# A change to a kernel

A Trainium2 kernel in Tile for eight cores. Each change is traced through the code before it is run; then its result is given, and at the end why.

## The reference

~~~python
import math
import jax, jax.numpy as jnp
from jax import lax
import numpy as np
D_MODEL = 1024
BATCH = 1
SEQ = 1024
DEPTH = 1
N_MIXERS = 2
N_CONV_LAYERS = (DEPTH + N_MIXERS - 1) // N_MIXERS
N_ATTN_LAYERS = DEPTH // N_MIXERS
CONV_KERNEL = 31
CONV_EXPAND = 2
HEAD_DIM = 128
HEADS_PER_GROUP = D_MODEL // HEAD_DIM
DILATED_GROUPS = ((128, 1), (512, 4), (2048, 16))
N_GROUPS = len(DILATED_GROUPS)
N_TOTAL_HEADS = N_GROUPS * HEADS_PER_GROUP
GROUP_WIDTH = HEADS_PER_GROUP * HEAD_DIM
QKV_WIDTH = N_GROUPS * 3 * GROUP_WIDTH
BLOCK = 128
ALIBI_MAX = 8.0
D_FF = 2816
FFN_KERNEL = 3
EPS = 1e-6
kernel_name = "hybrid_conformer_dilated_attn_convffn"
def rmsnorm(x, g):
    xf = x.astype(jnp.float32)
    y = xf * lax.rsqrt(jnp.mean(xf * xf, axis=-1, keepdims=True) + EPS)
    return (y * g.astype(jnp.float32)).astype(x.dtype)
def layernorm(x, g, b):
    xf = x.astype(jnp.float32)
    mu = jnp.mean(xf, axis=-1, keepdims=True)
    var = jnp.mean(jnp.square(xf - mu), axis=-1, keepdims=True)
    y = (xf - mu) * lax.rsqrt(var + EPS)
    return (y * g.astype(jnp.float32) + b.astype(jnp.float32)).astype(x.dtype)
def causal_dwconv(x, w, b):
    k, c = w.shape
    y = lax.conv_general_dilated(
        x, w.astype(x.dtype)[:, None, :], window_strides=(1,), padding=[(k - 1, 0)],
        dimension_numbers=("NWC", "WIO", "NWC"), feature_group_count=c)
    return y + b.astype(x.dtype)
def conformer_conv_module(h, w_in, b_in, dw, dw_b, ln_g, ln_b, w_out, b_out):
    u = h @ w_in + b_in
    a, g = jnp.split(u, 2, axis=-1)
    u = a * jax.nn.sigmoid(g)
    u = causal_dwconv(u, dw, dw_b)
    u = jax.nn.silu(layernorm(u, ln_g, ln_b))
    return u @ w_out + b_out
def dilated_branch(q, k, v, slopes, window, dilation):
    b, s, h, dh = q.shape
    n_back = window // dilation
    L = s // dilation
    nb = -(-L // BLOCK)
    Lp = nb * BLOCK
    n = b * dilation
    def to_sub(t):
        t = t.reshape(b, L, dilation, h, dh).transpose(0, 2, 1, 3, 4).reshape(n, L, h, dh)
        return jnp.pad(t, ((0, 0), (0, Lp - L), (0, 0), (0, 0)))
    def windows(t):
        t = jnp.pad(t, ((0, 0), (BLOCK, 0), (0, 0), (0, 0))).reshape(n, nb + 1, BLOCK, h, dh)
        return jnp.concatenate([t[:, :-1], t[:, 1:]], axis=2)
    qb = to_sub(q).reshape(n, nb, BLOCK, h, dh).astype(jnp.float32)
    kw = windows(to_sub(k)).astype(jnp.float32)
    vw = windows(to_sub(v)).astype(jnp.float32)
    scores = jnp.einsum("nbqhd,nbkhd->nbhqk", qb, kw) * (dh ** -0.5)
    qi = jnp.arange(BLOCK)[:, None]
    ki = jnp.arange(2 * BLOCK)[None, :]
    delta = qi + BLOCK - ki
    key_idx = jnp.arange(nb)[:, None, None] * BLOCK + ki[None] - BLOCK
    valid = (delta >= 0)[None] & (delta <= n_back)[None] & (key_idx >= 0)
    bias = -slopes.astype(jnp.float32)[:, None, None] * (delta * dilation).astype(jnp.float32)[None]
    scores = jnp.where(valid[None, :, None], scores + bias[None, None], -1e30)
    m = jnp.max(scores, axis=-1, keepdims=True)
    p = jnp.exp(scores - m)
    den = jnp.sum(p, axis=-1)
    lse = (m[..., 0] + jnp.log(den)).transpose(0, 1, 3, 2)
    o = jnp.einsum("nbhqk,nbkhd->nbqhd", p, vw) / den.transpose(0, 1, 3, 2)[..., None]
    o = o.reshape(n, Lp, h, dh)[:, :L].reshape(b, dilation, L, h, dh)
    o = o.transpose(0, 2, 1, 3, 4).reshape(b, s, h, dh)
    lse = lse.reshape(n, Lp, h)[:, :L].reshape(b, dilation, L, h)
    lse = lse.transpose(0, 2, 1, 3).reshape(b, s, h)
    return o, lse
def dilated_attention_mixer(h, w_qkv, q_norm, k_norm, w_out):
    b, s, _ = h.shape
    qkv = (h @ w_qkv).reshape(b, s, N_GROUPS, 3, HEADS_PER_GROUP, HEAD_DIM)
    slopes = jnp.asarray(
        2.0 ** (-ALIBI_MAX * (np.arange(N_TOTAL_HEADS, dtype=np.float32) + 1.0) / N_TOTAL_HEADS),
        dtype=jnp.float32).reshape(N_GROUPS, HEADS_PER_GROUP)
    qn = q_norm.reshape(N_GROUPS, HEADS_PER_GROUP, HEAD_DIM)
    kn = k_norm.reshape(N_GROUPS, HEADS_PER_GROUP, HEAD_DIM)
    outs, lses = [], []
    for g, (window, dilation) in enumerate(DILATED_GROUPS):
        q = rmsnorm(qkv[:, :, g, 0], qn[g])
        k = rmsnorm(qkv[:, :, g, 1], kn[g])
        o, lse = dilated_branch(q, k, qkv[:, :, g, 2], slopes[g], window, dilation)
        outs.append(o)
        lses.append(lse)
    wts = jax.nn.softmax(jnp.stack(lses, axis=0), axis=0)
    o = jnp.sum(wts[..., None] * jnp.stack(outs, axis=0), axis=0)
    return o.astype(h.dtype).reshape(b, s, GROUP_WIDTH) @ w_out
def conv_ffn(h, w_up, dw, dw_b, w_down):
    u = causal_dwconv(h @ w_up, dw, dw_b)
    g, v = jnp.split(u, 2, axis=-1)
    return (jax.nn.silu(g) * v) @ w_down
def setup_float32(seed: int = 0) -> dict:
    key = jax.random.key(0)
    ks = jax.random.split(key, 24)
    f32 = jnp.float32
    nrm = lambda k, shape, scale: jax.random.normal(k, shape, f32) * scale
    D, Lc, La = D_MODEL, N_CONV_LAYERS, N_ATTN_LAYERS
    return {
        "x": jax.random.normal(ks[0], (BATCH, SEQ, D), f32),
        "norm_mix": 1.0 + nrm(ks[1], (DEPTH, D), 0.02),
        "norm_ffn": 1.0 + nrm(ks[2], (DEPTH, D), 0.02),
        "cm_w_in": nrm(ks[3], (Lc, D, CONV_EXPAND * D), D ** -0.5),
        "cm_b_in": nrm(ks[4], (Lc, CONV_EXPAND * D), 0.02),
        "cm_dw": nrm(ks[5], (Lc, CONV_KERNEL, D), CONV_KERNEL ** -0.5),
        "cm_dw_b": nrm(ks[6], (Lc, D), 0.02),
        "cm_ln_g": 1.0 + nrm(ks[7], (Lc, D), 0.02),
        "cm_ln_b": nrm(ks[8], (Lc, D), 0.02),
        "cm_w_out": nrm(ks[9], (Lc, D, D), D ** -0.5),
        "cm_b_out": nrm(ks[10], (Lc, D), 0.02),
        "at_w_qkv": nrm(ks[11], (La, D, QKV_WIDTH), D ** -0.5),
        "at_q_norm": 1.0 + nrm(ks[12], (La, N_TOTAL_HEADS, HEAD_DIM), 0.02),
        "at_k_norm": 1.0 + nrm(ks[13], (La, N_TOTAL_HEADS, HEAD_DIM), 0.02),
        "at_w_out": nrm(ks[14], (La, GROUP_WIDTH, D), GROUP_WIDTH ** -0.5),
        "ff_w_up": nrm(ks[15], (DEPTH, D, 2 * D_FF), D ** -0.5),
        "ff_dw": nrm(ks[16], (DEPTH, FFN_KERNEL, 2 * D_FF), FFN_KERNEL ** -0.5),
        "ff_dw_b": nrm(ks[17], (DEPTH, 2 * D_FF), 0.02),
        "ff_w_down": nrm(ks[18], (DEPTH, D_FF, D), D_FF ** -0.5),
    }
def reference_float32(x, norm_mix, norm_ffn, cm_w_in, cm_b_in, cm_dw, cm_dw_b, cm_ln_g, cm_ln_b,
              cm_w_out, cm_b_out, at_w_qkv, at_q_norm, at_k_norm, at_w_out,
              ff_w_up, ff_dw, ff_dw_b, ff_w_down):
    for i in range(DEPTH):
        h = rmsnorm(x, norm_mix[i])
        j = i // N_MIXERS
        if i % N_MIXERS == 0:
            y = conformer_conv_module(h, cm_w_in[j], cm_b_in[j], cm_dw[j], cm_dw_b[j],
                                      cm_ln_g[j], cm_ln_b[j], cm_w_out[j], cm_b_out[j])
        else:
            y = dilated_attention_mixer(h, at_w_qkv[j], at_q_norm[j], at_k_norm[j], at_w_out[j])
        x = x + y
        x = x + conv_ffn(rmsnorm(x, norm_ffn[i]), ff_w_up[i], ff_dw[i], ff_dw_b[i], ff_w_down[i])
    return x
_drawn_inputs = setup_float32
def setup_float32(seed=0):
    import zlib
    import numpy as np
    out = dict(_drawn_inputs(seed))
    spreads = {}
    factors = {'norm_mix': 4.163,
     'norm_ffn': 4.129,
     'cm_b_in': 4.276,
     'cm_ln_g': 4.179,
     'cm_ln_b': 5.058,
     'cm_b_out': 3.004,
     'ff_dw_b': 4.381,
     'cm_dw_b': 5.21}
    for name, (base, spread) in spreads.items():
        noise = np.random.default_rng([zlib.crc32(name.encode()), seed]).standard_normal(out[name].shape)
        drawn = base * np.exp(spread * noise) if base else spread * noise
        out[name] = __import__('jax').numpy.asarray(drawn.astype(out[name].dtype))
    for name, factor in factors.items():
        out[name] = (out[name] * factor).astype(out[name].dtype)
    return out
def setup_inputs():
    return {k: jnp.asarray(v).astype(jnp.bfloat16) for k, v in setup_float32(0).items()}
def reference(**inputs):
    out = reference_float32(**{k: v.astype(jnp.float32) for k, v in inputs.items()})
    return jax.tree.map(lambda v: v.astype(jnp.bfloat16), out)
~~~

## The kernel

This version passes the check below.

~~~python
from contextlib import ExitStack
import ml_dtypes
import numpy as np
from concourse import bass, mybir
from concourse.libnrt import PhysicalAddress
from concourse.replica_groups import get_dma_mask_from_physical, logical_to_physical_core_id
BF = mybir.dt.bfloat16
F32 = mybir.dt.float32
AF = mybir.ActivationFunctionType
ALU = mybir.AluOpType
ET = mybir.EngineType
EPS = 1e-6
D = 1024
WARM = (6, 3, 3, 0, 2, 3, 2)
NB = 11
SYNC = mybir.DependencyInfo(mybir.DependencyClass.Sync, mybir.DependencyReason.DATA)
def input_shard_spec():
    return {
        "x": (None, ("core_a", "core_b"), None),
        "cm_dw": (None, None, "hbm"),
        "cm_dw_b": (None, "hbm"),
    }
def kernel(tc, ins, outs):
    nc = tc.nc
    x = ins["x"][0]
    out = outs[0][0]
    w_in = ins["cm_w_in"][0].rearrange("(k p) f -> p k f", p=128)
    w_out = ins["cm_w_out"][0].rearrange("(k p) f -> p k f", p=128)
    w_up = ins["ff_w_up"][0].rearrange("(k p) f -> p k f", p=128)
    w_down = ins["ff_w_down"][0].rearrange("(k p) f -> p k f", p=128)
    si = np.tile(np.eye(32), (4, 1))
    odd = (np.arange(128) // 32 % 2)[:, None]
    cst_np = np.concatenate([np.eye(128), si, si * (1 - odd), si * odd], axis=1).astype(ml_dtypes.bfloat16)
    cst_d = nc.inline_tensor(cst_np, name="cst")
    with ExitStack() as es:
        sb = es.enter_context(tc.sbuf_pool(name="sb", bufs=1))
        pp = es.enter_context(tc.psum_pool(name="pp", bufs=4))
        early = tc.sbuf_pool(name="early", bufs=1)
        se = early.__enter__()
        late = []
        def T(shape, dt, name):
            pool = sb
            if name in ("X2", "AA", "HF", "LN", "LZ", "Y"):
                pool = late[0]
            elif name in ("WI", "HT", "DG", "SG", "PT4", "junk", "junk2", "DWR", "DWT", "RB", "GL0", "GL1", "GL2", "GL3"):
                pool = se
            return pool.tile(shape, dt, name=name)
        def PA(dt=F32, n=512):
            return pp.tile([128, n], dt, name="pa", tag="A")
        def PB(dt=F32, n=512):
            return pp.tile([128, n], dt, name="pb", tag="B")
        U = T([128, 4, 296], BF, "U")
        UT = T([128, 8, 128], BF, "UT")
        B2 = T([128, 2, 8, 128], BF, "B2")
        HO, HP = B2[:, 0, :, :], B2[:, 1, :, :]
        HQ = T([128, 8, 260], BF, "HQ")
        HALO = T([128, 8, 2], BF, "HALO")
        A2 = T([128, NB, 128], BF, "A2")
        G = T([128, 4, 8, 256], BF, "G")
        es.enter_context(tc.manual_schedule(engines={ET.PE, ET.DVE, ET.Activation, ET.Pool, ET.SP}))
        X = T([128, 2, D], BF, "X")
        for s in range(2):
            nc.sync.dma_start(out=X[:, s, :], in_=x[s * 128:(s + 1) * 128, :])
        cst = T([128, 224], BF, "cst_sb")
        nc.scalar.dma_start(out=cst[:], in_=cst_d[:, :])
        ident, SI = cst[:, 0:128], cst[:, 128:160]
        SE = [cst[:, 160:192], cst[:, 192:224]]
        PRG = T([8, 128], BF, "PRG")
        PRB = T([12, 128], BF, "PRB")
        PR = T([112, 128], BF, "PR")
        DWR = T([128, 128], BF, "DWR")
        nc.vector.memset(DWR[:], 0.0)
        nc.vector.memset(U[:, :, 288:296], 0.0)
        nc.gpsimd.dma_start(out=PRG[:], in_=ins["norm_mix"][0].rearrange("(k p) -> k p", p=128))
        nc.gpsimd.dma_start(out=DWR[0:124, :], in_=ins["cm_dw"][0].rearrange("k (b p) -> (k b) p", p=128))
        dummy = T([128, 512], BF, "dummy")
        nc.vector.memset(dummy[:], 0.0)
        st = T([128, 8], F32, "st")
        nc.vector.memset(st[:], 1.0)
        ones = T([1, 128], BF, "ones")
        nc.vector.memset(ones[:], 1.0)
        oned = T([128, 128], BF, "oned")
        nc.vector.memset(oned[:], 1.0 / 1024)
        onef = T([128, 128], BF, "onef")
        nc.vector.memset(onef[:], 1.0)
        mhalf = T([128, 4], F32, "mhalf")
        nc.vector.memset(mhalf[:], -0.5)
        ZU = T([128, 32], BF, "ZU")
        nc.vector.memset(ZU[:], 0.0)
        HX = T([128, 8, 2], BF, "HX")
        ZH = T([128, 8, 2], BF, "ZH")
        nc.vector.memset(ZH[:], 0.0)
        tj = T([128, 2], F32, "tj")
        nc.scalar.activation(tj[:, 0:1], st[:, 0:1], AF.Sigmoid)
        h = nc.sync.partition_id() % 2
        vh = nc.vector.partition_id() % 2
        bi = ins["cm_b_in"][0]
        ROW = T([1, 1024], BF, "ROW")
        fdw = ins["ff_dw"][0]
        fdb = ins["ff_dw_b"][0]
        small = []
        for v in range(2):
            small.append((PRB[4 * v:4 * v + 4, :], bi[bass.ds(h * 512 + v * 1024, 512)].rearrange("(k p) -> k p", p=128)))
        small.append((PRB[8:12, :], ins["cm_dw_b"][0].rearrange("(k p) -> k p", p=128)))
        small.append((ROW[:, 0:1024], ins["cm_b_out"][0:1, :]))
        for i, nm in enumerate(("cm_ln_g", "cm_ln_b")):
            for o in range(2):
                hh = h if o == 0 else 1 - h
                small.append((PR[8 * i + 4 * o:8 * i + 4 * o + 4, :], ins[nm][0, bass.ds(hh * 512, 512)].rearrange("(k p) -> k p", p=128)))
        small.append((PR[16:24, :], ins["norm_ffn"][0].rearrange("(k p) -> k p", p=128)))
        for gv in range(2):
            for k in range(3):
                r0 = 24 + gv * 33 + k * 11
                small.append((PR[r0:r0 + 11, :], fdw[k, bass.ds(h * 1408 + gv * 2816, 1408)].rearrange("(b p) -> b p", p=128)))
            r0 = 90 + gv * 11
            small.append((PR[r0:r0 + 11, :], fdb[bass.ds(h * 1408 + gv * 2816, 1408)].rearrange("(b p) -> b p", p=128)))
        def small_loads(n):
            for _ in range(min(n, len(small))):
                dst, src = small.pop(0)
                nc.sync.dma_start(out=dst, in_=src)
        WI = T([128, 8, 2, 512], BF, "WI")
        for c in range(2):
            for gv in (1, 0):
                nc.sync.dma_start(out=WI[:, :, gv, c * 256:(c + 1) * 256], in_=w_in[:, :, bass.ds(h * 512 + gv * 1024 + c * 256, 256)])
                small_loads(3 if gv == 1 and c == 0 else 1)
        hist = []
        def load(dst, src, gate=None):
            i = nc.sync.dma_start(out=dst, in_=src).ins
            if len(hist) >= 2:
                tc.add_manual_dep(i, hist[-2].name, SYNC, reason="throttle")
            if gate is not None:
                tc.add_manual_dep(i, gate.name, SYNC, reason="gate")
            hist.append(i)
        WO = T([128, 8, D], BF, "WO")
        WU = T([128, 8, 2, 1408], BF, "WU")
        WD = T([128, 22, D], BF, "WD")
        wo_pieces = []
        for o in range(2):
            for j in range(2):
                hh = h if o == 0 else 1 - h
                k0 = 4 * o + 2 * j
                wo_pieces.append((WO[:, k0:k0 + 2, :], w_out[:, bass.ds(hh * 4 + 2 * j, 2), :]))
        wu_pieces = []
        for lo, n in ((0, 256), (256, 256), (512, 256), (768, 256), (1024, 384)):
            for gv in range(2):
                wu_pieces.append((WU[:, :, gv, lo:lo + n], w_up[:, :, bass.ds(h * 1408 + gv * 2816 + lo, n)]))
        wd_pieces = []
        for c in range(4):
            for o in range(2):
                hh = h if o == 0 else 1 - h
                wd_pieces.append((WD[:, o * NB:(o + 1) * NB, c * 256:(c + 1) * 256], w_down[:, bass.ds(hh * NB, NB), c * 256:(c + 1) * 256]))
        pieces = wo_pieces + wu_pieces + wd_pieces
        for p_ in pieces[:4]:
            load(*p_)
            small_loads(4)
        def warm(n, cols=512, P=PB):
            w_ = P()
            for _ in range(n):
                nc.tensor.matmul(w_[:, 0:cols], lhsT=dummy[:, 0:128], rhs=dummy[:, 0:cols], start=True, stop=True)
        with tc.collective(
            replica_groups=[list(range(8))],
            shared_outs=[U[:], UT[:], HP, HALO[:], A2[:], G[:]],
            sems=20,
        ) as cc:
            sem_i = [0]
            def next_sem():
                sem_i[0] += 1
                return cc.sems[sem_i[0] - 1]
            def send(arm, rank, dst, src, sem, eight=False):
                base = arm.logical - arm.logical % 8
                pp_ = logical_to_physical_core_id(base + rank, arm.node_id_4)
                pa = PhysicalAddress.from_phys(pp_, node_id=arm.node_id_4)
                mask = get_dma_mask_from_physical(arm.pa.phys, pp_)
                if eight:
                    bits = [e for e in range(16) if mask >> e & 1][-8:]
                    mask = sum(1 << e for e in bits)
                    assert len(bits) == 8
                else:
                    assert mask == 0xFFFF, hex(mask)
                cc.remote_dma(dst, src, remote_sem=sem, pid=pa.pnc, routing_id=pa.rid, dma_engine_mask=mask)
            def rsqrt(dst, src, n=1):
                nc.gpsimd.tensor_tensor(out=dst, in0=src, in1=mhalf[:, 0:n], op=ALU.pow)
            warm(WARM[0])
            junk = T([128, 512], BF, "junk")
            junk2 = T([128, 512], BF, "junk2")
            r1 = T([128, 4], F32, "r1")
            vv = T([128, 4], F32, "vv")
            dg = [T([128, 128], BF, f"dg{s}") for s in range(2)]
            sq = T([128, 4], F32, "sq")
            def sumsq(s):
                nc.scalar.activation(junk[:], X[:, s, 512:1024], AF.Square, scale=1 / 32.0, accum_out=sq[:, 2 * s:2 * s + 1])
                nc.vector.scalar_tensor_tensor(out=junk2[:], in0=X[:, s, 0:512], scalar=1 / 1024.0, in1=X[:, s, 0:512], op0=ALU.mult, op1=ALU.mult, accum_out=sq[:, 2 * s + 1:2 * s + 2])
            def var(s):
                nc.vector.scalar_tensor_tensor(out=vv[:, s:s + 1], in0=sq[:, 2 * s + 1:2 * s + 2], scalar=EPS, in1=sq[:, 2 * s:2 * s + 1], op0=ALU.add, op1=ALU.add)
            ptp = PB(BF, 1024)
            nc.tensor.transpose(ptp[:, 0:8], PRG[:], ident[0:8, 0:8])
            pt = [PA() for _ in range(4)]
            for s in range(2):
                sumsq(s)
                var(s)
                for k in range(8):
                    o = (k % 2) * 256 + s * 128
                    nc.tensor.matmul(pt[k // 2][:, o:o + 128], lhsT=X[:, s, k * 128:(k + 1) * 128], rhs=ident, start=True, stop=True)
            ptd = PB(BF, 1024)
            nc.tensor.transpose(ptd[:, 0:128], DWR[:], ident)
            rsqrt(r1[:, 0:2], vv[:, 0:2], 2)
            warm(WARM[6])
            PC0 = T([128, 20], F32, "PC0")
            nc.vector.tensor_copy(PC0[:, 0:8], ptp[:, 0:8])
            DWT = T([128, 128], BF, "DWT")
            HT = T([128, 8, 256], BF, "HT")
            for k in range(8):
                src = pt[k // 2][:, (k % 2) * 256:(k % 2) * 256 + 256]
                if k in (2, 3, 6, 7):
                    nc.scalar.activation(HT[:, k, :], src, AF.Copy, scale=PC0[:, k:k + 1])
                else:
                    nc.vector.tensor_scalar(HT[:, k, :], src, PC0[:, k:k + 1], None, ALU.mult)
                if k == 2:
                    nc.scalar.copy(DWT[:], ptd[:, 0:128])
                for s in range(2 if k == 1 else 0):
                    nc.vector.tensor_scalar(dg[s][:], ident, r1[:, s:s + 1], None, ALU.mult)
            XO = T([128, D], BF, "XO")
            dwt = DWT[:].rearrange("p (c e s b) -> p c s e b", c=2, e=2, s=8)
            DG = T([128, 4, 2, 8, 2, 32], BF, "DG")
            def diag(b, cs=(0, 1)):
                for c in cs:
                    nc.gpsimd.tensor_tensor(
                        out=DG[:, b, c, :, :, :],
                        in0=dwt[:, c, :, :, b].unsqueeze(3).to_broadcast([128, 8, 2, 32]),
                        in1=SI.unsqueeze(1).unsqueeze(1).to_broadcast([128, 8, 2, 32]), op=ALU.mult)
            SG = T([128, 4, 256], BF, "SG")
            PT4 = T([128, 4, 4, 264], BF, "PT4")
            CT = T([128, 2, 4, 128], BF, "CT")
            SQ = T([128, 8, 128], BF, "SQ")
            korder = (0, 2, 1, 3, 4, 6, 5, 7)
            RB = T([128, 256], BF, "RB")
            GL = [T([128, 256], BF, f"GL{i}") for i in range(4)]
            pa_ = {}
            def mm8(b, gv):
                p = PB()
                for i, k in enumerate(korder):
                    nc.tensor.matmul(p[:, 0:256], lhsT=WI[:, k, gv, b * 128:(b + 1) * 128], rhs=HT[:, k, :], start=(i == 0), stop=(i == 7))
                return p
            def gate_mm(b):
                pa_[b, 1] = mm8(b, 1)
            def gate(b):
                nc.vector.tensor_tensor(out=GL[b % 2][:], in0=pa_[b, 1][:, 0:256], in1=RB[:], op=ALU.mult)
                nc.scalar.activation(SG[:, b, :], GL[b % 2][:], AF.Sigmoid, bias=PC0[:, 12 + b:13 + b])
            def val(b):
                p = mm8(b, 0)
                nc.vector.tensor_tensor(out=GL[2 + b % 2][:], in0=p[:, 0:256], in1=RB[:], op=ALU.mult)
                return nc.vector.scalar_tensor_tensor(out=U[:, b, 32:288], in0=GL[2 + b % 2][:], scalar=PC0[:, 8 + b:9 + b], in1=SG[:, b, :], op0=ALU.add, op1=ALU.mult).ins
            def halo(b):
                sem = next_sem()
                for arm in tc.SwitchCoreId([ET.Pool], n=128):
                    r = arm.logical % 8
                    src = U[:, b, 258:288] if r < 6 else ZU[:, 0:30]
                    send(arm, (r + 2) % 8, U[:, b, 2:32], src, sem, eight=True)
                return sem
            last_cs, last_pt, last_own = [None], [None], [None]
            def conv(b, sem, P):
                cc.wait_inc(sem, 8, acquire=[U[:, b, 2:32]])
                banks = [P() for _ in range(4)]
                for s in range(8):
                    for i in range(4):
                        for c in range(2):
                            k = 16 * c + s
                            nc.tensor.matmul(
                                banks[i][64 * c:64 * c + 64, 0:264],
                                lhsT=DG[32 * i:32 * i + 32, b, c, s, :, :].rearrange("p e m -> p (e m)"),
                                rhs=U[32 * i:32 * i + 32, b, k + 2:k + 266],
                                start=(s == 0), stop=(s == 7),
                                tile_position=(32 * i, 64 * c), skip_group_check=True)
                for i in range(4):
                    if i % 2 == 0:
                        nc.scalar.copy(PT4[:, b, i, :], banks[i][:, 0:264])
                    else:
                        last_pt[0] = nc.vector.tensor_copy(PT4[:, b, i, :], banks[i][:, 0:264]).ins
            def combine(b, P):
                for s in range(2):
                    c = P()
                    for e in range(2):
                        for i in range(4):
                            t0 = s * 128 + 8 * e
                            nc.tensor.matmul(c[32 * i:32 * i + 32, 0:128], lhsT=SE[e], rhs=PT4[:, b, i, t0:t0 + 128], start=(e == 0), stop=(e == 1), tile_position=(0, 32 * i), skip_group_check=True)
                    if s == 0:
                        nc.scalar.activation(CT[:, s, b, :], c[:, 0:128], AF.Identity, bias=PC0[:, 16 + b:17 + b])
                    else:
                        last_cs[0] = nc.vector.tensor_scalar(CT[:, s, b, :], c[:, 0:128], PC0[:, 16 + b:17 + b], None, ALU.add).ins
            def exchange(lo, hi):
                sem = next_sem()
                for arm in tc.SwitchCoreId([ET.Pool], n=128):
                    r = arm.logical % 8
                    send(arm, r ^ 1, UT[:, 4 + lo:4 + hi, :], CT[:, 1 - r % 2, lo:hi, :], sem)
                return sem
            def own(lo, hi):
                last_own[0] = nc.vector.tensor_copy(UT[:, lo:hi, :], CT[:, bass.ds(vh, 1), lo:hi, :].rearrange("p s k t -> p (s k) t")).ins
                nc.scalar.activation(SQ[:, lo:hi, :], UT[:, lo:hi, :], AF.Square)
            def theirs(lo, hi):
                nc.vector.tensor_tensor(out=SQ[:, 4 + lo:4 + hi, :], in0=UT[:, 4 + lo:4 + hi, :], in1=UT[:, 4 + lo:4 + hi, :], op=ALU.mult)
            lst = []
            def moments(lo, hi):
                for k in range(lo, hi):
                    for i, src in enumerate((UT, SQ)):
                        nc.tensor.matmul(lst[1][:, i:i + 1], lhsT=src[:, k, :], rhs=oned[:, 0:1], start=(k == 0), stop=(k == 7), skip_group_check=True)
                    nc.tensor.matmul(lst[0][:, 0:128], lhsT=oned[:], rhs=UT[:, k, :], start=(k == 0), stop=(k == 7))
            diag(0)
            diag(1, (0,))
            gate_mm(0)
            prb = PA()
            for t in range(2):
                nc.tensor.matmul(prb[:, t * 128:t * 128 + 128], lhsT=onef[:], rhs=dg[t][:], start=True, stop=True)
            nc.vector.tensor_copy(RB[:], prb[:, 0:256])
            ptb = PA(BF, 1024)
            nc.tensor.transpose(ptb[:, 0:12], PRB[:], ident[0:12, 0:12])
            nc.vector.tensor_copy(PC0[:, 8:20], ptb[:, 0:12])
            gate(0)
            val(0)
            w0 = halo(0)
            gate_mm(1)
            gate(1)
            val(1)
            w1 = halo(1)
            diag(1, (1,))
            diag(2)
            gate_mm(2)
            gate(2)
            conv(0, w0, PA)
            val(2)
            w2 = halo(2)
            diag(3)
            conv(1, w1, PA)
            combine(0, PB)
            gate_mm(3)
            gate(3)
            u3 = val(3)
            nc.vector.tensor_copy(XO[:], X[:, bass.ds(vh, 1), :].rearrange("p s f -> p (s f)"))
            load(*pieces[4], gate=u3)
            nc.scalar.activation(tj[:, 1:2], st[:, 0:1], AF.Silu)
            w3 = halo(3)
            conv(2, w2, PA)
            combine(1, PB)
            s01 = exchange(0, 2)
            load(*pieces[5], gate=last_cs[0])
            ptp1 = PB(BF, 1024)
            nc.tensor.transpose(ptp1[:, 0:112], PR[:], ident[0:112, 0:112])
            PC1 = T([128, 112], F32, "PC1")
            nc.scalar.copy(PC1[:], ptp1[:, 0:112])
            conv(3, w3, PA)
            combine(2, PB)
            s2 = exchange(2, 3)
            combine(3, PB)
            s3 = exchange(3, 4)
            own(0, 2)
            own(2, 4)
            for i_, p_ in enumerate(pieces[6:11]):
                load(*p_, gate=last_own[0] if i_ == 0 else None)
            lst += [PA(), PA()]
            spans = ((0, 512), (512, 256), (768, 256))
            px = [PB() for _ in spans]
            def prelude(i):
                o, n = spans[i]
                nc.tensor.matmul(px[i][:, 0:n], lhsT=ones[:], rhs=ROW[:, o:o + n], start=True, stop=False)
                nc.tensor.matmul(px[i][:, 0:n], lhsT=ident, rhs=XO[:, o:o + n], start=False, stop=False)
            prelude(0)
            warm(WARM[0 + 1])
            moments(0, 4)
            cc.wait_inc(s01, 16, acquire=[UT[:, 4:6, :]])
            theirs(0, 2)
            moments(4, 6)
            cc.wait_inc(s2, 16, acquire=[UT[:, 6:7, :]])
            theirs(2, 3)
            moments(6, 7)
            cc.wait_inc(s3, 16, acquire=[UT[:, 7:8, :]])
            theirs(3, 4)
            early.__exit__(None, None, None)
            ft = es.enter_context(tc.sbuf_pool(name="ft", bufs=3))
            late.append(es.enter_context(tc.sbuf_pool(name="late", bufs=1)))
            moments(7, 8)
            prelude(1)
            prelude(2)
            warm(WARM[4])
            mp, qp = lst
            mb = T([128, 128], BF, "mb")
            rb = T([128, 128], BF, "rb")
            dgr = T([128, 128], BF, "dgr")
            nc.scalar.copy(mb[:], mp[:, 0:128])
            nc.vector.tensor_scalar(vv[:, 0:1], qp[:, 0:1], -1.0, None, ALU.mult)
            nc.vector.tensor_scalar(vv[:, 1:2], qp[:, 0:1], vv[:, 0:1], EPS, ALU.mult, ALU.add)
            nc.vector.tensor_scalar(vv[:, 2:3], qp[:, 1:2], vv[:, 1:2], EPS, ALU.add, ALU.max)
            rsqrt(r1[:, 2:3], vv[:, 2:3])
            LN = T([128, 8, 128], BF, "LN")
            LZ = T([128, 8, 128], BF, "LZ")
            Y = T([128, 8, 128], BF, "Y")
            nc.vector.tensor_tensor(out=LN[:], in0=UT[:], in1=mb[:].unsqueeze(1).to_broadcast([128, 8, 128]), op=ALU.subtract)
            nc.vector.tensor_scalar(dgr[:], ident, r1[:, 2:3], None, ALU.mult)
            prb = PB()
            nc.tensor.matmul(prb[:, 0:128], lhsT=onef[:], rhs=dgr[:], start=True, stop=True)
            nc.vector.tensor_copy(rb[:], prb[:, 0:128])
            warm(WARM[5], P=PA)
            for k0, k1 in ((0, 2), (2, 5), (5, 8)):
                nc.vector.tensor_tensor(out=LZ[:, k0:k1, :], in0=LN[:, k0:k1, :], in1=rb[:].unsqueeze(1).to_broadcast([128, k1 - k0, 128]), op=ALU.mult)
            for k in range(8):
                nc.scalar.activation(Y[:, k, :], LZ[:, k, :], AF.Silu, bias=PC1[:, 8 + k:9 + k], scale=PC1[:, k:k + 1])
            for k in range(8):
                for i in range(2):
                    o, n = spans[i]
                    nc.tensor.matmul(px[i][:, 0:n], lhsT=Y[:, k, :], rhs=WO[:, k, o:o + n], start=False, stop=(k == 7))
            for k in range(8):
                o, n = spans[2]
                nc.tensor.matmul(px[2][:, 0:n], lhsT=Y[:, k, :], rhs=WO[:, k, o:o + n], start=False, stop=(k == 7))
            HF = T([128, D], BF, "HF")
            jk = T([128, 512], BF, "jk")
            jk2 = T([128, 512], BF, "jk2")
            nc.scalar.activation(jk[:], px[0][:], AF.Square, scale=1 / 32.0, accum_out=st[:, 3:4])
            nc.vector.tensor_copy(HF[:, 512:768], px[1][:, 0:256])
            nc.vector.scalar_tensor_tensor(out=jk2[:, 0:256], in0=HF[:, 512:768], scalar=1 / 1024.0, in1=HF[:, 512:768], op0=ALU.mult, op1=ALU.mult, accum_out=st[:, 4:5])
            nc.scalar.activation(jk[:, 0:256], px[2][:, 0:256], AF.Square, scale=1 / 32.0, accum_out=st[:, 5:6])
            nc.vector.tensor_scalar(vv[:, 3:4], st[:, 4:5], st[:, 3:4], EPS, ALU.add, ALU.add)
            nc.vector.tensor_tensor(out=st[:, 6:7], in0=vv[:, 3:4], in1=st[:, 5:6], op=ALU.add)
            nc.vector.tensor_copy(HF[:, 0:512], px[0][:])
            rsqrt(r1[:, 3:4], st[:, 6:7])
            nc.scalar.copy(HF[:, 768:1024], px[2][:, 0:256])
            warm(WARM[2])
            dgf = T([128, 128], BF, "dgf")
            nc.vector.tensor_scalar(dgf[:], ident, r1[:, 3:4], None, ALU.mult)
            pf = [PA() for _ in range(4)]
            for k in range(8):
                nc.tensor.matmul(pf[k // 2][:, (k % 2) * 128:(k % 2 + 1) * 128], lhsT=HF[:, k * 128:(k + 1) * 128], rhs=dgf[:], start=True, stop=True)
            for k in range(8):
                src = pf[k // 2][:, (k % 2) * 128:(k % 2 + 1) * 128]
                if k // 2 % 2:
                    ho_last = nc.scalar.activation(HO[:, k, :], src, AF.Copy, scale=PC1[:, 16 + k:17 + k]).ins
                else:
                    nc.vector.tensor_scalar(HO[:, k, :], src, PC1[:, 16 + k:17 + k], None, ALU.mult)
            hx_i = nc.vector.tensor_copy(HX[:], HO[:, :, 126:128]).ins
            load(*pieces[11], gate=hx_i)
            for p_ in pieces[12:]:
                load(*p_)
            hs = [next_sem(), next_sem()]
            hx = next_sem()
            for arm in tc.SwitchCoreId([ET.Pool], n=128):
                r = arm.logical % 8
                for i in range(2):
                    send(arm, r ^ 1, HP[:, 4 * i:4 * i + 4, :], HO[:, 4 * i:4 * i + 4, :], hs[i])
                if r % 2 == 1:
                    src = ZH if r == 7 else HX
                    for s in range(2):
                        send(arm, (r + 1 + s) % 8, HALO[:], src[:], hx, eight=True)
            nc.vector.tensor_copy(HQ[:, :, 132:260], HO)
            cc.wait_inc(hs[0], 16, acquire=[HP[:, 0:4, :]])
            nc.vector.tensor_copy(HQ[:, 0:4, 2:130], HP[:, 0:4, :])
            cc.wait_inc(hs[1], 16, acquire=[HP[:, 4:8, :]])
            nc.vector.tensor_copy(HQ[:, 4:8, 2:130], HP[:, 4:8, :])
            nc.vector.tensor_copy(HQ[:, :, bass.ds(vh * 130, 2)], B2[:, bass.ds(vh, 1), :, 126:128].rearrange("p s k t -> p (s k) t"))
            cc.wait_inc(hx, 8, acquire=[HALO[:]])
            nc.vector.tensor_copy(HQ[:, :, bass.ds((1 - vh) * 130, 2)], HALO[:])
            X2 = T([128, D], F32, "X2")
            for p, (o, n) in zip(px, spans):
                nc.scalar.copy(X2[:, o:o + n], p[:, 0:n])
            AA = T([128, 2, NB, 128], BF, "AA")
            groups = ((0, 3), (3, 6), (6, 9), (9, 10), (10, 11))
            ends = {g[1] - 1: g for g in groups}
            tiles = {}
            EARLY = 6
            def group(g):
                return PA() if g % 2 == 0 else PB()
            def upmm(g, p, part):
                b, gv = g // 2, g % 2
                for k in range(8):
                    lhsT = WU[:, k, gv, b * 128:(b + 1) * 128]
                    if part == "own":
                        nc.tensor.matmul(p[:, 132:260], lhsT=lhsT, rhs=HO[:, k, :], start=(k == 0), stop=(k == 7), skip_group_check=True)
                    elif part == "rest":
                        nc.tensor.matmul(p[:, 0:132], lhsT=lhsT, rhs=HQ[:, k, 0:132], start=(k == 0), stop=(k == 7), skip_group_check=True)
                    else:
                        nc.tensor.matmul(p[:, 0:260], lhsT=lhsT, rhs=HQ[:, k, :], start=(k == 0), stop=(k == 7))
            eps_ = {}
            for g in range(EARLY):
                eps_[g] = group(g)
                upmm(g, eps_[g], "own")
            warm(WARM[3])
            for g in range(EARLY):
                upmm(g, eps_[g], "rest")
            def up(b):
                ps = []
                for gv in range(2):
                    g = 2 * b + gv
                    p = eps_[g] if g in eps_ else group(g)
                    if g >= EARLY:
                        upmm(g, p, "all")
                    ps.append(p[:, 0:260].rearrange("p (s t) -> p s t", s=2))
                w = lambda gv, kk: PC1[:, 24 + gv * 33 + kk * 11 + b:25 + gv * 33 + kk * 11 + b]
                t0 = [ft.tile([128, 2, 128], F32, name=f"t0{gv}") for gv in range(2)]
                t1 = [ft.tile([128, 2, 128], F32, name=f"t1{gv}") for gv in range(2)]
                t2 = [ft.tile([128, 2, 128], BF, name=f"t2{gv}") for gv in range(2)]
                nc.scalar.activation(t0[0][:], ps[0][:, :, 2:130], AF.Identity, bias=PC1[:, 90 + b:91 + b], scale=w(0, 2))
                if b > 0:
                    gated(b - 1)
                nc.scalar.activation(t0[1][:], ps[1][:, :, 2:130], AF.Identity, bias=PC1[:, 101 + b:102 + b], scale=w(1, 2))
                for gv in range(2):
                    nc.vector.scalar_tensor_tensor(out=t1[gv][:], in0=ps[gv][:, :, 1:129], scalar=w(gv, 1), in1=t0[gv][:], op0=ALU.mult, op1=ALU.add)
                for gv in range(2):
                    nc.vector.scalar_tensor_tensor(out=t2[gv][:], in0=ps[gv][:, :, 0:128], scalar=w(gv, 0), in1=t1[gv][:], op0=ALU.mult, op1=ALU.add)
                tiles[b] = t2
                if b > 0:
                    prod(b - 1)
            def gated(b):
                sg = ft.tile([128, 2, 128], BF, name="sgate")
                nc.scalar.activation(sg[:], tiles[b][0][:], AF.Silu)
                tiles[b] = (sg, tiles[b][1])
            def prod(b):
                sg, v_ = tiles[b]
                eng = nc.gpsimd if b < 9 else nc.vector
                eng.tensor_tensor(out=AA[:, :, b, :], in0=sg[:], in1=v_[:], op=ALU.mult)
                if b in ends:
                    lo, hi = ends[b]
                    sem = next_sem()
                    for arm in tc.SwitchCoreId([ET.Pool], n=128):
                        r = arm.logical % 8
                        send(arm, r ^ 1, A2[:, lo:hi, :], AA[:, 0, lo:hi, :], sem)
                    cc.wait_inc(sem, 16, acquire=[A2[:, lo:hi, :]])
            for b in range(NB):
                up(b)
            gated(NB - 1)
            prod(NB - 1)
            pd = {}
            def down(c, gs):
                p = pd[c] if c in pd else pd.setdefault(c, PA())
                for lo, hi in gs:
                    for own in (1, 0):
                        for b in range(lo, hi):
                            nc.tensor.matmul(p[:, 0:256], lhsT=AA[:, 1, b, :] if own else A2[:, b, :], rhs=WD[:, (0 if own else NB) + b, c * 256:(c + 1) * 256], start=(b == 0 and own == 1), stop=(b == NB - 1 and not own))
            def finish(c):
                nc.vector.tensor_tensor(out=G[:, c, 0, :], in0=pd[c][:, 0:256], in1=X2[:, c * 256:(c + 1) * 256], op=ALU.add)
                sem = next_sem()
                for arm in tc.SwitchCoreId([ET.Pool, ET.SP], n=128):
                    r = arm.logical % 8
                    if r > 0:
                        send(arm, 0, G[:, c, r, :], G[:, c, 0, :], sem, eight=True)
                    else:
                        cc.wait_inc(sem, 56, acquire=[G[:, c, 1:8, :]])
                        nc.sync.dma_start(out=out[:, c * 256:(c + 1) * 256].rearrange("(r p) d -> p r d", p=128), in_=G[:, c, :, :])
            down(0, groups[:-2])
            down(1, groups[:-2])
            down(0, groups[-2:])
            finish(0)
            down(1, groups[-2:])
            finish(1)
            for c in (2, 3):
                down(c, groups)
                finish(c)
~~~

## The check

Each version is built for the chip and then run in the instruction-level simulator with its race detector on. The run must end, and the outputs must be finite and agree with the reference within bounds. A version can fail by a data race, a semaphore race, a deadlock, NaN or inf, wrong values, a read of memory that it has not written, or a refusal by the build. The simulator fills memory that was never written with NaN and refuses most reads of bytes that still belong to an earlier tile. Tile gives a tile its slot at its first write; tiles of one tag take their slots in the order in which the code first writes them, while other ready work may be reordered; a deadlock over slots is found when the kernel is built. The race detector takes semaphore waits and drains, with what follows from them, as order. Queue order serves between TensorE's matmuls and transposes, except in the row-tile case below; on another engine it does not order a compute instruction's write after an earlier compute instruction's read, whatever the distance. It also counts as data races, when nothing orders them, two engines on one PSUM bank and 32-partition quadrant, reads included; two matmuls from different row tiles of one tiling mode into one bank and quadrant; and two Pool instructions in which different Q7 cores both read or both write the same 16 partitions, the cores being counted from each operand's start partition. A wait on an engine's compute instruction covers its earlier compute instructions. Most reads of SBUF or PSUM bytes last written under another tensor's name are refused, padding included.

## Change 1, to the kernel above

~~~diff
--- before.py
+++ after.py
@@ -11,7 +11,7 @@
 ET = mybir.EngineType
 EPS = 1e-6
 D = 1024
-WARM = (6, 3, 3, 0, 2, 3, 2)
+WARM = (5, 0, 3, 0, 2, 3, 2)
 NB = 11
 SYNC = mybir.DependencyInfo(mybir.DependencyClass.Sync, mybir.DependencyReason.DATA)
 def input_shard_spec():
@@ -30,7 +30,7 @@
     w_down = ins["ff_w_down"][0].rearrange("(k p) f -> p k f", p=128)
     si = np.tile(np.eye(32), (4, 1))
     odd = (np.arange(128) // 32 % 2)[:, None]
-    cst_np = np.concatenate([np.eye(128), si, si * (1 - odd), si * odd], axis=1).astype(ml_dtypes.bfloat16)
+    cst_np = np.concatenate([si, si * (1 - odd), si * odd], axis=1).astype(ml_dtypes.bfloat16)
     cst_d = nc.inline_tensor(cst_np, name="cst")
     with ExitStack() as es:
         sb = es.enter_context(tc.sbuf_pool(name="sb", bufs=1))
@@ -40,7 +40,7 @@
         late = []
         def T(shape, dt, name):
             pool = sb
-            if name in ("X2", "AA", "HF", "LN", "LZ", "Y"):
+            if name in ("X2", "AA", "HF", "LN", "LZ", "Y", "gj"):
                 pool = late[0]
             elif name in ("WI", "HT", "DG", "SG", "PT4", "junk", "junk2", "DWR", "DWT", "RB", "GL0", "GL1", "GL2", "GL3"):
                 pool = se
@@ -61,18 +61,22 @@
         X = T([128, 2, D], BF, "X")
         for s in range(2):
             nc.sync.dma_start(out=X[:, s, :], in_=x[s * 128:(s + 1) * 128, :])
-        cst = T([128, 224], BF, "cst_sb")
-        nc.scalar.dma_start(out=cst[:], in_=cst_d[:, :])
-        ident, SI = cst[:, 0:128], cst[:, 128:160]
-        SE = [cst[:, 160:192], cst[:, 192:224]]
+        cst = T([128, 96], BF, "cst_sb")
+        SI = cst[:, 0:32]
+        SE = [cst[:, 32:64], cst[:, 64:96]]
+        idt = T([128, 128], BF, "idt")
+        ident = idt[:]
+        nc.vector.memset(ident, 0.0)
+        nc.gpsimd.affine_select(out=ident, in_=ident, compare_op=ALU.not_equal, fill=1.0, base=0, pattern=[[-1, 128]], channel_multiplier=1)
         PRG = T([8, 128], BF, "PRG")
         PRB = T([12, 128], BF, "PRB")
         PR = T([112, 128], BF, "PR")
         DWR = T([128, 128], BF, "DWR")
         nc.vector.memset(DWR[:], 0.0)
         nc.vector.memset(U[:, :, 288:296], 0.0)
-        nc.gpsimd.dma_start(out=PRG[:], in_=ins["norm_mix"][0].rearrange("(k p) -> k p", p=128))
-        nc.gpsimd.dma_start(out=DWR[0:124, :], in_=ins["cm_dw"][0].rearrange("k (b p) -> (k b) p", p=128))
+        nc.scalar.dma_start(out=PRG[:], in_=ins["norm_mix"][0].rearrange("(k p) -> k p", p=128))
+        nc.scalar.dma_start(out=DWR[0:124, :], in_=ins["cm_dw"][0].rearrange("k (b p) -> (k b) p", p=128))
+        nc.scalar.dma_start(out=cst[:], in_=cst_d[:, :])
         dummy = T([128, 512], BF, "dummy")
         nc.vector.memset(dummy[:], 0.0)
         st = T([128, 8], F32, "st")
@@ -231,7 +235,6 @@
             SG = T([128, 4, 256], BF, "SG")
             PT4 = T([128, 4, 4, 264], BF, "PT4")
             CT = T([128, 2, 4, 128], BF, "CT")
-            SQ = T([128, 8, 128], BF, "SQ")
             korder = (0, 2, 1, 3, 4, 6, 5, 7)
             RB = T([128, 256], BF, "RB")
             GL = [T([128, 256], BF, f"GL{i}") for i in range(4)]
@@ -295,15 +298,11 @@
                 return sem
             def own(lo, hi):
                 last_own[0] = nc.vector.tensor_copy(UT[:, lo:hi, :], CT[:, bass.ds(vh, 1), lo:hi, :].rearrange("p s k t -> p (s k) t")).ins
-                nc.scalar.activation(SQ[:, lo:hi, :], UT[:, lo:hi, :], AF.Square)
-            def theirs(lo, hi):
-                nc.vector.tensor_tensor(out=SQ[:, 4 + lo:4 + hi, :], in0=UT[:, 4 + lo:4 + hi, :], in1=UT[:, 4 + lo:4 + hi, :], op=ALU.mult)
             lst = []
             def moments(lo, hi):
                 for k in range(lo, hi):
-                    for i, src in enumerate((UT, SQ)):
-                        nc.tensor.matmul(lst[1][:, i:i + 1], lhsT=src[:, k, :], rhs=oned[:, 0:1], start=(k == 0), stop=(k == 7), skip_group_check=True)
-                    nc.tensor.matmul(lst[0][:, 0:128], lhsT=oned[:], rhs=UT[:, k, :], start=(k == 0), stop=(k == 7))
+                    nc.tensor.matmul(lst[1][:, 0:128], lhsT=UT[:, k, :], rhs=UT[:, k, :], start=(k == 0), stop=(k == 7), skip_group_check=True)
+                    nc.tensor.matmul(lst[1][:, 128:129], lhsT=UT[:, k, :], rhs=oned[:, 0:1], start=(k == 0), stop=(k == 7), skip_group_check=True)
             diag(0)
             diag(1, (0,))
             gate_mm(0)
@@ -331,10 +330,10 @@
             diag(3)
             conv(1, w1, PA)
             combine(0, PB)
+            nc.vector.tensor_copy(XO[:], X[:, bass.ds(vh, 1), :].rearrange("p s f -> p (s f)"))
             gate_mm(3)
             gate(3)
             u3 = val(3)
-            nc.vector.tensor_copy(XO[:], X[:, bass.ds(vh, 1), :].rearrange("p s f -> p (s f)"))
             load(*pieces[4], gate=u3)
             nc.scalar.activation(tj[:, 1:2], st[:, 0:1], AF.Silu)
             w3 = halo(3)
@@ -342,15 +341,15 @@
             combine(1, PB)
             s01 = exchange(0, 2)
             load(*pieces[5], gate=last_cs[0])
+            conv(3, w3, PA)
             ptp1 = PB(BF, 1024)
             nc.tensor.transpose(ptp1[:, 0:112], PR[:], ident[0:112, 0:112])
             PC1 = T([128, 112], F32, "PC1")
-            nc.scalar.copy(PC1[:], ptp1[:, 0:112])
-            conv(3, w3, PA)
             combine(2, PB)
             s2 = exchange(2, 3)
             combine(3, PB)
             s3 = exchange(3, 4)
+            nc.scalar.copy(PC1[:], ptp1[:, 0:112])
             own(0, 2)
             own(2, 4)
             for i_, p_ in enumerate(pieces[6:11]):
@@ -366,17 +365,16 @@
             warm(WARM[0 + 1])
             moments(0, 4)
             cc.wait_inc(s01, 16, acquire=[UT[:, 4:6, :]])
-            theirs(0, 2)
             moments(4, 6)
             cc.wait_inc(s2, 16, acquire=[UT[:, 6:7, :]])
-            theirs(2, 3)
             moments(6, 7)
             cc.wait_inc(s3, 16, acquire=[UT[:, 7:8, :]])
-            theirs(3, 4)
+            moments(7, 8)
+            for k in range(8):
+                nc.tensor.matmul(lst[0][:, 0:128], lhsT=oned[:], rhs=UT[:, k, :], start=(k == 0), stop=(k == 7))
             early.__exit__(None, None, None)
             ft = es.enter_context(tc.sbuf_pool(name="ft", bufs=3))
             late.append(es.enter_context(tc.sbuf_pool(name="late", bufs=1)))
-            moments(7, 8)
             prelude(1)
             prelude(2)
             warm(WARM[4])
@@ -385,10 +383,12 @@
             rb = T([128, 128], BF, "rb")
             dgr = T([128, 128], BF, "dgr")
             nc.scalar.copy(mb[:], mp[:, 0:128])
-            nc.vector.tensor_scalar(vv[:, 0:1], qp[:, 0:1], -1.0, None, ALU.mult)
-            nc.vector.tensor_scalar(vv[:, 1:2], qp[:, 0:1], vv[:, 0:1], EPS, ALU.mult, ALU.add)
-            nc.vector.tensor_scalar(vv[:, 2:3], qp[:, 1:2], vv[:, 1:2], EPS, ALU.add, ALU.max)
-            rsqrt(r1[:, 2:3], vv[:, 2:3])
+            gj = T([128, 128], BF, "gj")
+            nc.vector.tensor_scalar(vv[:, 0:1], qp[:, 128:129], -1.0, None, ALU.mult)
+            nc.vector.tensor_scalar(vv[:, 2:3], qp[:, 128:129], vv[:, 0:1], EPS, ALU.mult, ALU.add)
+            nc.vector.scalar_tensor_tensor(out=gj[:], in0=qp[:, 0:128], scalar=1 / 1024.0, in1=ident, op0=ALU.mult, op1=ALU.mult, accum_out=vv[:, 1:2])
+            nc.vector.tensor_scalar(vv[:, 3:4], vv[:, 1:2], vv[:, 2:3], EPS, ALU.add, ALU.max)
+            rsqrt(r1[:, 2:3], vv[:, 3:4])
             LN = T([128, 8, 128], BF, "LN")
             LZ = T([128, 8, 128], BF, "LZ")
             Y = T([128, 8, 128], BF, "Y")
@@ -396,9 +396,10 @@
             nc.vector.tensor_scalar(dgr[:], ident, r1[:, 2:3], None, ALU.mult)
             prb = PB()
             nc.tensor.matmul(prb[:, 0:128], lhsT=onef[:], rhs=dgr[:], start=True, stop=True)
+            warm(WARM[5], P=PA)
+            nc.vector.tensor_tensor(out=LZ[:, 0:2, :], in0=LN[:, 0:2, :], in1=prb[:, 0:128].unsqueeze(1).to_broadcast([128, 2, 128]), op=ALU.mult)
             nc.vector.tensor_copy(rb[:], prb[:, 0:128])
-            warm(WARM[5], P=PA)
-            for k0, k1 in ((0, 2), (2, 5), (5, 8)):
+            for k0, k1 in ((2, 5), (5, 8)):
                 nc.vector.tensor_tensor(out=LZ[:, k0:k1, :], in0=LN[:, k0:k1, :], in1=rb[:].unsqueeze(1).to_broadcast([128, k1 - k0, 128]), op=ALU.mult)
             for k in range(8):
                 nc.scalar.activation(Y[:, k, :], LZ[:, k, :], AF.Silu, bias=PC1[:, 8 + k:9 + k], scale=PC1[:, k:k + 1])
@@ -464,7 +465,7 @@
             tiles = {}
             EARLY = 6
             def group(g):
-                return PA() if g % 2 == 0 else PB()
+                return PB() if g % 2 == 0 else PA()
             def upmm(g, p, part):
                 b, gv = g // 2, g % 2
                 for k in range(8):
@@ -534,13 +535,21 @@
             def finish(c):
                 nc.vector.tensor_tensor(out=G[:, c, 0, :], in0=pd[c][:, 0:256], in1=X2[:, c * 256:(c + 1) * 256], op=ALU.add)
                 sem = next_sem()
+                sem2 = next_sem() if c == 3 else sem
                 for arm in tc.SwitchCoreId([ET.Pool, ET.SP], n=128):
                     r = arm.logical % 8
                     if r > 0:
-                        send(arm, 0, G[:, c, r, :], G[:, c, 0, :], sem, eight=True)
+                        send(arm, 0, G[:, c, r, :], G[:, c, 0, :], sem if r < 4 else sem2, eight=True)
                     else:
-                        cc.wait_inc(sem, 56, acquire=[G[:, c, 1:8, :]])
-                        nc.sync.dma_start(out=out[:, c * 256:(c + 1) * 256].rearrange("(r p) d -> p r d", p=128), in_=G[:, c, :, :])
+                        rows = out[:, c * 256:(c + 1) * 256].rearrange("(r p) d -> p r d", p=128)
+                        if c < 3:
+                            cc.wait_inc(sem, 56, acquire=[G[:, c, 1:8, :]])
+                            nc.sync.dma_start(out=rows, in_=G[:, c, :, :])
+                        else:
+                            cc.wait_inc(sem, 24, acquire=[G[:, c, 1:4, :]])
+                            nc.sync.dma_start(out=rows[:, 0:4, :], in_=G[:, c, 0:4, :])
+                            cc.wait_inc(sem2, 32, acquire=[G[:, c, 4:8, :]])
+                            nc.sync.dma_start(out=rows[:, 4:8, :], in_=G[:, c, 4:8, :])
             down(0, groups[:-2])
             down(1, groups[:-2])
             down(0, groups[-2:])
~~~

### Trace

1. The diff, hunk by hunk.
 - `WARM`: entry 0 goes 6→5, entry 1 goes 3→0.
 - `cst` shrinks to 96 columns; `idt` is built by a DVE memset and a Pool `affine_select`.
 - `PRG`, `DWR` and `cst` load from the ACT queue.
 - `SQ` and `theirs` go. `moments` puts a Gram matrix in `lst[1][:, 0:128]` and a mean in column 128. The `lst[0]` matmuls become a later loop.
 - The `XO` copy moves up; `ptp1` moves after `conv(3)`, and its evacuation after `exchange(3, 4)`.
 - New `gj` in the late pool; `vv` columns are reassigned.
 - The first `LZ` piece reads `prb` in PSUM.
 - `group` swaps tags A and B.
 - `finish(3)` uses a second semaphore and two output DMAs.

2. Is `idt` an identity, complete before use? The memset gives zeros. `pattern=[[-1, 128]]` with `channel_multiplier=1` yields p - j. `not_equal` keeps 0 off the diagonal and fills 1.0 where p = j. Input and output are the same bytes on the same partitions, so each Q7 core rewrites only its own 16. Tile tracks DVE→Pool→PE through `idt`. Closed.

3. Are the moved loads legal? `PRG` and `DWR` are bf16 to bf16 without a cast, so the ACT queue may issue them. `DWR` is memset before its DMA, and rows 124 to 127 keep zero. `SI` is `cst[:, 0:32]`; `SE` is columns 32:64 and 64:96, matching the new concatenation. Nothing reads the old columns 128:224.

4. SBUF: per partition `SQ` gives back 2048 bytes and `cst` 256; `idt` and `gj` take 256 each. Usage falls before padding. `T(..., "gj")` uses `late[0]`, appended before that line. Closed.

5. Can tag B deadlock around `ptp1`? After its transpose, `ptp1` holds one of four slots until `nc.scalar.copy(PC1[:], ptp1[:, 0:112])`, which now follows `combine(3, PB)`. `combine(2)` and `combine(3)` write four B tiles in between, five with `ptp1`. In strict rotation the fifth would need `ptp1`. The starting code shows otherwise: `px[0]`, a warm tile, `px[1]`, `px[2]`, another warm tile, while `px[0]` stays live to the `X2` copies. That works only if the fifth takes a released slot. Here the first `combine(2)` tile is released by its `CT` activation, ahead of the `PC1` copy on ACT. No cycle.

6. Later slots. `warm(0)` writes nothing and takes no slot. `px` holds three B slots; `prb` and warm tiles pass through the fourth. Early groups 0, 2, 4 now use B and 1, 3, 5 use A. `X2` copies from `px` are emitted before them, and `pf` is evacuated into `HO`. From b = 3 each `up` takes one B and one A. `pd` comes after `up`. Closed.

7. Does removing `theirs` lose a wait? The `cc.wait_inc` calls remain, with `acquire` on `UT[:, 4:6]`, `6:7` and `7:8`, before the matmuls that read those parts. The `lst[0]` loop follows all three. `UT` lives in `sb`, so closing the early pool does not touch it.

8. Are the new DVE operands legal? `scalar_tensor_tensor` has one PSUM tensor, `qp[:, 0:128]`, and one SBUF tensor, `ident`; the accumulator is fp32. The new `LZ` operation reads SBUF `LN` and PSUM `prb`, again one PSUM tensor. `warm(WARM[5], P=PA)` writes another bank, because a bank-sized tile is live in `prb`. `vv` algebra: column 0 = -m, column 2 = EPS - m², column 1 = trace-style diagonal/1024, column 3 = their sum plus EPS, floored at EPS. This is the variance if `qp` holds the full sums.

9. Does `qp` hold full sums? At k = 0:
 `nc.tensor.matmul(lst[1][:, 0:128], ..., start=(k == 0), ...)`
 `nc.tensor.matmul(lst[1][:, 128:129], ..., start=(k == 0), ...)`
 Both outputs lie in one 2 KiB bank and all four quadrants. The Trainium skill's PSUM page says that a start matmul clears the written bits over the whole bank on each quadrant it touches, leaving the data. So the first writes G0 and sets bits 0 to 127; the second clears those bits and sets only column 128.

10. Continue. At k = 1 the Gram matmul has start=False and finds bits 0 to 127 clear, so it overwrites G0 with G1 and sets the bits. At k = 2 it adds; at k = 4, after `s01`, it adds; at k = 7 it ends with G1+...+G7. Column 128 starts last and keeps its bits, so it holds all eight terms. `skip_group_check=True` waives a group check; it does not alter the bits.

11. Was that present before? Columns 0 and 1 of `lst[1]` both started at k = 0 with the mean in column 0 first. The mean lost its k = 0 term, while the square sum in column 1 was complete. The lost term enters only through m², small beside E[x²] when the channel mean is small. Now the square sum comes first and takes the loss, so the old result's tolerance does not carry over.

12. Size: the diagonal sums 896 of 1024 channels but is divided by 1024. With similar channel blocks, variance falls to about 7/8 and `r1[:, 2:3]` rises by 1/sqrt(0.875), about 6.9%. `LZ` is scaled by that; `Y` passes through Silu with gains near 4.2, so the mixer output shifts about 7%. It dominates the residual `X`, and the later RMS norm removes only the part common to both. A rough estimate is a few percent at the output. The exact bound is not printed.

13. `finish(3)`: semaphores are 4 halo + 3 exchange + 2 `hs` + 1 `hx` + 5 product + 4 finish + 1 = 20, equal to `sems=20`. Ranks 1 to 3 give 3×8 = 24 on `sem`; ranks 4 to 7 give 4×8 = 32 on `sem2`. Each wait acquires the rows its DMA reads; row 0 is the local `G` write. `rows[:, 0:4, :]` and `4:8` cover all eight ranks. No semaphore race.

14. The moved `XO` copy reads loaded `X` and precedes `prelude`. The `PC1` copy precedes its first use in `Y`. Neither fails.

15. Forecast: slots, semaphores and operand rules close. The one fault is the second start in the `lst[1]` bank, which drops the k = 0 Gram block on every core and schedule. It yields finite but wrong variance, with no race or error. The remaining doubt is whether a few percent at the output exceeds the unseen bound.

Verdict before the run: it gives wrong values (chance of passing: 36 in 100).

### Result

The version gave wrong values.

~~~text
AssertionError: relative error 3.457668e-02 > 2e-2
assert 0.03457667605725603 < 0.02
~~~

## Trying a fix

Steps 9 to 12 of the trace found this fault. The relative error 3.457668e-02, above the bound 2e-2, fits their few percent from the Gram block lost in `lst[1][:, 0:128]` at k = 0. The second line's 0.03457667605725603 is the same error. No other printed bank restarts columns beside an unfinished group in its quadrants.

~~~diff
--- before.py
+++ after.py
@@ -303,5 +303,5 @@
                 for k in range(lo, hi):
                     nc.tensor.matmul(lst[1][:, 0:128], lhsT=UT[:, k, :], rhs=UT[:, k, :], start=(k == 0), stop=(k == 7), skip_group_check=True)
-                    nc.tensor.matmul(lst[1][:, 128:129], lhsT=UT[:, k, :], rhs=oned[:, 0:1], start=(k == 0), stop=(k == 7), skip_group_check=True)
+                    nc.tensor.matmul(lst[1][:, 128:129], lhsT=UT[:, k, :], rhs=oned[:, 0:1], start=False, stop=(k == 7), skip_group_check=True)
             diag(0)
             diag(1, (0,))
~~~

The Gram matmul at k = 0 clears the written bits of the whole bank. Column 128 then finds its bit clear and overwrites, so both sums keep all eight terms. The risk is that a first write without a start is treated as a read of bytes of an earlier tile, or that a second numerical error was hidden. The failed run's overwrite at k = 1 speaks for the written bits being followed, so the first risk weighs little. Chance of passing: 88 in 100.

The patched version passed the check.

The run confirms the one-line patch in the simulator; the patched version was not run on a chip. It cures the fault: one start serves the bank, and neither sum loses its k = 0 term. Of the forecast's risks, neither the refusal of a first write without a start nor a hidden error beyond the bound appeared. It gives up nothing of the change and relies on the Gram matmul being issued first.

## Why change 1 failed

The rule that decides the case is on the Trainium skill's PSUM page: a start matmul clears the written bits of its whole 2 KiB bank on the quadrants it writes, and a matmul without a start then overwrites where the bit is clear. The passing kernel broke it too, but its mean column started first and took the loss, while the square sum stayed whole. A chip would be harmed: the page reports the clearing as measured on trn2, without an error.

The trace in hindsight. The forecast was right, and steps 9 and 10 decided it. Step 12's "about 6.9%" holds for equal blocks, 1/sqrt(0.875) = 1.069. The result settles step 15's doubt about the bound: it is 2e-2, and the patched version is within it. Step 13's count of 20 semaphores recounts correctly. Step 8 has one slip: column 3 is not the sum of columns 1 and 2 "plus EPS". Column 2 already contains EPS, and the operation adds `vv[:, 2:3]` and then takes the maximum with EPS, so EPS is added once. The slip has no bearing on the result.

To carry over. When a change merges or reorders accumulation groups in one PSUM bank, list each start in issue order and find which unfinished group, on the quadrants that the start writes, loses the terms it has summed so far, then ask how much they weigh in the result.
